# A change to a kernel

A Trainium2 kernel in raw Bass. Each change is traced through the code before it is run; then its result is given, and at the end why.

## The inputs

From the reference program:

~~~python
D_MODEL = 1024
BATCH = 1
SEQ = 256
DEPTH = 1
NORM_EPS = 1e-6
RWKV_HEAD = 64
RWKV_HEADS = D_MODEL // RWKV_HEAD
RWKV_DIM = RWKV_HEADS * RWKV_HEAD
DECAY_LORA = 64
ICLR_LORA = 64
GATE_LORA = 160
GN_EPS = 64e-5
RWKV_SPLIT = (RWKV_DIM, RWKV_DIM, RWKV_DIM, DECAY_LORA, ICLR_LORA, GATE_LORA)
RWKV_COLS = sum(RWKV_SPLIT)
NSA_HEAD = 64
NSA_HEADS = D_MODEL // NSA_HEAD
NSA_GROUPS = 4
NSA_HPG = NSA_HEADS // NSA_GROUPS
NSA_KV = NSA_GROUPS * NSA_HEAD
CMP_BLOCK = 32
CMP_STRIDE = 16
CMP_HIDDEN = 128
SLC_BLOCK = 64
N_SELECT = 16
WINDOW = 512
Q_BLOCK = 128
NSA_SPLIT = (NSA_HEADS * NSA_HEAD,) + (NSA_KV,) * 6 + (3 * NSA_HEADS,)
NSA_COLS = sum(NSA_SPLIT)
GATE_COLS = 2 * D_MODEL
IN_COLS = RWKV_COLS + NSA_COLS + GATE_COLS
D_FF = ((8 * D_MODEL // 3 + 255) // 256) * 256
CONV_W = 3
NEG_INF = -1e30
TINY = 1e-30
FORCE = 1e9
DEPTH_2 = 2
BLOCK = 128
EPS = 1e-6
HEAD_DIM = 64
SB_HEADS = 8
SW_HEADS = 8
SW_KV_HEADS = 2
SW_GROUP = SW_HEADS // SW_KV_HEADS
def setup_inputs(seed=0):
    out = dict(first_inputs(seed))
    for name, value in second_inputs(seed + 1).items():
        if name != "x":
            out[name + "_2"] = value
    return out
def setup_inputs(seed=0):
    import zlib
    import numpy as np
    out = dict(_drawn_inputs(seed))
    spreads = {}
    factors = {'rwkv_ln_b': 3.568,
     'cmp_pos_k': 8.0,
     'ffn_conv_b': 3.046,
     'attn_norm_2': 6.861,
     'ffn_norm_2': 4.414,
     'even_sinks_2': 8.0,
     'mla_q_norm_2': 8.0,
     'mla_kv_norm_2': 8.0,
     'final_norm_2': 2.842}
    for name, (base, spread) in spreads.items():
        noise = np.random.default_rng([zlib.crc32(name.encode()), seed]).standard_normal(out[name].shape)
        drawn = base * np.exp(spread * noise) if base else spread * noise
        out[name] = __import__('jax').numpy.asarray(drawn.astype(out[name].dtype))
    for name, factor in factors.items():
        out[name] = (out[name] * factor).astype(out[name].dtype)
    return out
~~~

## The kernel

This version passes the check below. Parts that the changes do not touch are left out, as marked.

~~~python
from contextlib import ExitStack
import math
import numpy as np
import concourse.bass as bass
from concourse import mybir
F32 = mybir.dt.float32
F32R = mybir.dt.float32r
I32 = mybir.dt.int32
ALU = mybir.AluOpType
ACT = mybir.ActivationFunctionType
AX = mybir.AxisListType.X
P = 128
S = 256
D = 1024
KT = D // P
NB = S // P
HD = 64
H = D // HD
PAIRS = H // 2
CH = 64
NC = S // CH
GROUPS = 4
HPG = H // GROUPS
N_CMP = (S - 32) // 16 + 1
SB_HEADS = 8
SW_HEADS = 8
Q_RANK, KV_RANK, ROPE = 384, 256, 32
F_FF = 2816
FT = F_FF // P
RING = 4
UNIT = 2048
# ... lines 32 to 34 left out
SCALE = HD ** -0.5
# ... lines 36 to 43 left out
U = {}
N_UNITS = 0
for _name, _n in PLAN:
    U[_name] = N_UNITS
# ... lines 48 to 60 left out
N_SMALL = 0
# ... lines 62 to 69 left out
def build(nc, ins, out):
    weights, aux_d, const_d, small_d, rows_d, swbias_d, x_d, pos_d = ins
    with ExitStack() as ctx:
        def sb(name, shape, dt=F32):
            return ctx.enter_context(nc.sbuf_tensor(name, shape, dt))
        def sem(name):
            return ctx.enter_context(nc.semaphore(name))
        ps = [ctx.enter_context(nc.psum_tensor(f"ps{i}", [P, 512], F32)) for i in range(8)]
        ring = sb("ring", [P, RING, UNIT])
        x = sb("x", [P, NB, D])
        xn = sb("xn", [P, NB, D])
        hT = sb("hT", [P, KT, S])
        oT = sb("oT", [P, KT, S])
        cst = sb("cst", [P, N_CONST])
# ... lines 84 to 90 stand in the diff
        sc = sb("sc", [P, 2, KEYS])
        pT = sb("pT", [P, 2, KEYS])
        mx = sb("mx", [P, 2, 8])
# ... lines 94 to 97 left out
        w_hi, w_lo = sb("w_hi", [P, 2, UNIT], F32R), sb("w_lo", [P, 2, UNIT], F32R)
        h_hi, h_lo = sb("h_hi", [P, KT, S], F32R), sb("h_lo", [P, KT, S], F32R)
# ... lines 100 to 113 left out
        def small(name):
            return sml[:, SO[name][0]:SO[name][1]]
        ident = const("ident")
# ... lines 117 to 197 left out
        unit_done = sem("unit_done")
# ... lines 199 to 202 left out
        out_done = sem("out_done")
        phases = {}
        def phase_end(e):
            phases[id(e)] = phases.get(id(e), 0) + 1
            e.drain().then_inc(phase, 1)
            e.wait_ge(phase, 4 * phases[id(e)])
        def arrived(e, u, i=0, step=RING):
            assert step == RING
            e.wait_ge(slot_full[u % RING], 16 * (u // RING + 1) + 16 * i)
        norms = ["mix", "ffn0", "attn1", "ffn1", "attn2", "ffn2"]
        sq_ready = sem("sq_ready")
        root_ready = sem("root_ready")
# ... lines 215 to 220 stand in the diff
        zs_ready, mixed, cum_ready, exp_ready = map(sem, ("zs_ready", "mixed", "cum_ready", "exp_ready"))
        nrm_ready, bkar_ready, gram, p0_ready = map(sem, ("nrm_ready", "bkar_ready", "gram", "p0_ready"))
        shift_ready = sem("shift_ready")
        q0_mm, q0_ready = sem("q0_mm"), sem("q0_ready")
        pow_mm, pq_ready, z_mm, z_ready = map(sem, ("pow_mm", "pq_ready", "z_mm", "z_ready"))
        r_mm, r_ready, u_mm, u_ready = map(sem, ("r_mm", "r_ready", "u_mm", "u_ready"))
        ds_mm, state_ready = sem("ds_mm"), sem("state_ready")
        y_mm, y_ready, mean_mm, yq_ready, var_mm = map(sem, ("y_mm", "y_ready", "mean_mm", "yq_ready", "var_mm"))
        rstd_root, rwkv_tail = sem("rstd_root"), sem("rwkv_tail")
# ... lines 230 to 240 left out
        ga_ready, gb_done, gb_ready, m_ready, sq2_ready, sum_ready, root2_ready, post_done = map(sem, (
            "ga_ready", "gb_done", "gb_ready", "m_ready", "sq2_ready", "sum_ready", "root2_ready", "post_done"))
        ff_copied, ff_conv, ff_tanh, ff_free, ff_act = map(sem, (
            "ff_copied", "ff_conv", "ff_tanh", "ff_free", "ff_act"))
        w_hi_d, w_hi_p, w_lo_d, w_lo_p, h_hi_ready, act_split = map(sem, (
# ... lines 246 to 249 left out
        for name, n in (("ffn0", FU), ("even", 9), ("even_out", 4), ("ffn1", FU), ("mla", 3), ("mla_out", 4),
# ... lines 251 to 256 stand in the diff
                for j in range(1, 5):
# ... lines 258 to 264 left out
        WH = UNIT // 2
        e_lo, e_hi, v_out = map(sem, ("e_lo", "e_hi", "v_out"))
# ... lines 267 to 269 left out
        apart = sem("apart")
        swb_in, rope_pos, final_ready = map(sem, ("swb_in", "rope_pos", "final_ready"))
# ... lines 272 to 278 left out
        def _(sp):
            sp.dma_start(x[:], x_d).then_inc(params_in, 16)
            sp.dma_start(cst[:], const_d).then_inc(params_in, 16)
            sp.dma_start(sml[:], small_d).then_inc(params_in, 16)
            for u in range(RING):
                sp.dma_start(ring[:, u, :], weights[u]).then_inc(slot_full[u], 16)
            groups = N_UNITS // RING
            with sp.Fori(1, groups) as i:
                for j in range(RING):
                    sp.wait_ge(unit_done, i * RING + (j - RING + 1))
                    sp.dma_start(ring[:, j, :], weights[i * RING + j]).then_inc(slot_full[j], 16)
# ... lines 290 to 295 stand in the diff
                w = ring[:, u % RING, :].rearrange("p (k c) -> p k c", k=KT)
                for k in range(keys):
                    m = pe.matmul(dst, w[:, k, tile * P:tile * P + width], rhs[:, k, :],
# ... lines 299 to 305 left out
            def transposes(src):
                pe.wait_ge(xn_ready, n_norm.setdefault("pe", 0) + 1)
                n_norm["pe"] += 1
                for k in range(KT):
                    for b in range(NB):
                        m = pe.transpose(ps[4 + k // 2][:, (k % 2) * S + b * P:(k % 2) * S + b * P + P],
                                         src[:, b, k * P:(k + 1) * P], ident)
                    if k % 2:
                        m.then_inc(tr_ready, 1)
            def t_rows(u0, lhs, n_units, i=0):
# ... lines 316 to 328 stand in the diff
                        pe.wait_ge(gb_done, n - 1)
                    u = U["gate_b"] + n
                    arrived(pe, u)
# ... lines 332 to 340 left out
            def attention(insts, n0, fill=iter(()), rate=(0, 0)):
                N = len(insts)
                for s in range(N + 2):
# ... lines 344 to 360 left out
                    if s >= 2:
# ... lines 362 to 365 left out
                        pe.matmul(o[:, 0:HD], pT[:, t % 2, 0:P], values(0), start=True, stop=True)
# ... lines 367 to 390 stand in the diff
                    unit(j, FT // 4)
# ... lines 392 to 417 stand in the diff
            pe.wait_ge(params_in, 48)
# ... lines 419 to 637 left out
            for m in range(4):
                if m >= 2:
                    pe.wait_ge(m_ready, m - 1)
# ... lines 641 to 663 stand in the diff
                m = split_product(ps[2][:, b * P:(b + 1) * P],
                                  [([t[:, k, b * P:(b + 1) * P] for t in h], [t[:, k, P:2 * P] for t in w])
                                   for k in range(KT)])
# ... lines 667 to 673 stand in the diff
                                      first=n == 0, last=n == 1)
# ... lines 675 to 684 left out
                           for h in range(4)], SW0 + 4 * i)
# ... lines 686 to 701 stand in the diff
# ... lines 702 to 748 left out
# ... lines 749 to 760 stand in the diff
                act.drain()
                for b in range(NB):
                    m = act.activation(xn[:, b, :], src[:, b, :], ACT.Square, accum_out=stat[:, b:b + 1])
                m.then_inc(sq_ready, 1)
                act.drain()
                act.activation(stat[:, 2:4], stat[:, 0:2], ACT.Sqrt, bias=stat[:, 7:8],
                               scale=1.0 / D).then_inc(root_ready, 1)
# ... lines 768 to 778 left out
            def take_mixer(n):
                act.wait_ge(unit_done, U["gate_b"] + n + 1)
                dst, f = (gbT, ACT.Tanh) if n < 4 else (mT, ACT.Copy)
                act.activation(dst[:, 2 * (n % 4):2 * (n % 4) + 2, :].rearrange("p a t -> p (a t)"), ps[6 + n % 2][:], f,
                               scale=0.5 if n < 4 else 1.0).then_inc(gb_done, 1)
            def exponentials(N, n0, before=lambda s: None):
                for s in range(N):
                    before(s)
                    act.wait_ge(max_ready, n0 + s + 1)
                    act.activation(sc[:, s % 2, 0:P], sc[:, s % 2, 0:P], ACT.Exp, bias=mx[:, s % 2, 2:3],
                                   accum_out=mx[:, s % 2, 4:5])
                    act.activation(sc[:, s % 2, P:KEYS], sc[:, s % 2, P:KEYS], ACT.Exp, bias=mx[:, s % 2, 3:4],
# ... lines 791 to 802 stand in the diff
                for q in range(4):
                    act.wait_ge(tr_ready, 4 * n + q + 1)
                    for k in (2 * q, 2 * q + 1):
                        m = act.activation(h_hi[:, k, :], ps[4 + q][:, (k % 2) * S:(k % 2 + 1) * S],
                                           ACT.Copy, scale=1.0 if gain is None else gain[:, k:k + 1])
# ... lines 808 to 816 stand in the diff
                split_unit(u0, 1)
                split_input(None)
# ... lines 819 to 971 left out
            for s in sorted(due):
                if s >= 4 * HPG * 2:
                    for n in due[s]:
# ... lines 975 to 993 stand in the diff
                src = ps[m % 2][0:HD, :].rearrange("p (a t) -> p a t", a=2)
                dst = (qa, qa, ka, ka, qb, qb, kb)[m]
                if m < 6:
                    act.activation(dst[0:HD, 4 * (m % 2):4 * (m % 2) + 4:2, :], src, ACT.Copy,
                                   scale=1.0 if m in (2, 3) else SCALE).then_inc(e_lo, 1)
                else:
                    act.activation(kb[0:HD, 0, :], src[:, 0, :], ACT.Copy).then_inc(e_lo, 1)
# ... lines 1001 to 1019 left out
            def sink_exponentials(n0):
                for s in range(4):
                    act.wait_ge(max_ready, n0 + s + 1)
                    act.activation(sc[:, s % 2, 0:P], sc[:, s % 2, 0:P], ACT.Exp, bias=mx[:, s % 2, 2:3],
                                   accum_out=mx[:, s % 2, 4:5])
                    act.activation(sc[:, s % 2, P:KEYS], sc[:, s % 2, P:KEYS], ACT.Exp, bias=mx[:, s % 2, 3:4],
                                   accum_out=mx[:, s % 2, 5:6])
                    act.activation(mx[:, s % 2, 6:8], mx[:, s % 2, 2:4], ACT.Exp,
                                   bias=sink_st[:, s % 2:s % 2 + 1]).then_inc(p_ready, 1)
            with act.Fori(0, 2) as i:
                sink_exponentials(SW0 + 4 * i)
# ... lines 1031 to 1045 stand in the diff
                    split_unit(U["mla_down"], 2)
                for t in range(2):
# ... lines 1048 to 1050 left out
                    dst = cq[:, k, :] if k < 3 else ckv[:, k - 3, :]
# ... lines 1052 to 1063 left out
            for t in range(8):
                act.wait_ge(m_ev, H + t + 1)
                act.activation(kmT[0:HD, 2 * t, :], ps[t % 2][0:HD, 0:S], ACT.Copy).then_inc(k_lo, 1)
# ... lines 1067 to 1070 left out
            with act.Fori(0, 4) as i:
                exponentials(4, MLA0 + 4 * i)
# ... lines 1073 to 1085 stand in the diff
                n = n_norm.setdefault("dve", 0)
                n_norm["dve"] += 1
                r = n_norm['root'] = n_norm.get('root', 0) + 1
                dve.wait_ge(root_ready, r)
                dve.reciprocal(stat[:, 4:6], stat[:, 2:4])
                dve.drain()
                for b in range(NB):
                    m = dve.tensor_scalar(xn[:, b, :], src[:, b, :], stat[:, 4 + b:5 + b], None, ALU.mult)
                m.then_inc(xn_ready, 1)
# ... lines 1095 to 1104 left out
            def attention(N, n0, finish, sink=None, middle=None):
                for s in range(N + 2):
# ... lines 1107 to 1135 left out
                    if s >= 2:
                        t = s - 2
                        dve.drain()
# ... lines 1139 to 1161 stand in the diff
                    dve.wait_ge(h_hi_ready, 4 * (n - 1) + q + 1)
                    for k in (2 * q, 2 * q + 1):
                        src = ps[4 + q][:, (k % 2) * S:(k % 2 + 1) * S]
                        if gain is None:
                            dve.tensor_tensor(h_lo[:, k, :], src, h_hi[:, k, :].bitcast(F32), ALU.subtract)
                        else:
                            dve.scalar_tensor_tensor(h_lo[:, k, :], src, gain[:, k:k + 1],
# ... lines 1169 to 1181 stand in the diff
                split_input(None)
            def ffn_units(u0, n_ffn, body, tail=None):
# ... lines 1184 to 1212 left out
            def ffn_act(u0, n_ffn):
                ffn_units(u0, n_ffn, lambda j, i: gated(n_ffn, j, i, ps[j % 4][:, 0:S], ps[j % 4][:, S:2 * S]))
            dve.drain().then_inc(max_ready, HEAD0)
# ... lines 1216 to 1221 stand in the diff
            dve.memset(lz, 0.0)
# ... lines 1223 to 1454 left out
            for m in range(4):
                dve.wait_ge(unit_done, U["branch_b"] + m + 1)
                two = slice(2 * m, 2 * m + 2)
# ... lines 1458 to 1482 stand in the diff
                src = ps[m % 2][HD:P, :].rearrange("p (a t) -> p a t", a=2)
                dst = (qa, qa, ka, ka, qb, qb, kb)[m]
# ... lines 1485 to 1523 left out
            prepare_out(U["even_out"], "even_out")
# ... lines 1525 to 1549 stand in the diff
            dve.drain()
# ... lines 1551 to 1608 left out
            prepare_out(U["mla_out"], "mla_out")
# ... lines 1610 to 1641 stand in the diff
                    pool.wait_ge(ff_act, 4 + n_ffn * FT + m + 1)
                    pool.sem_inc(apart, 1)
                    pool.tensor_copy(a_hi[:, m, :], act_f[:, j % 2, :])
                    pool.drain()
                    pool.tensor_tensor(a_lo[:, m, :], act_f[:, j % 2, :], a_hi[:, m, :].bitcast(F32),
                                       ALU.subtract).then_inc(act_split, 1)
                if n_ffn == 0:
                    in_steps(pool, lambda j, i: split_unit(u0, f"ffn{n_ffn}", j + 2, i), split_act)
                else:
                    def step(j, i):
                        split_unit(u0, f"ffn{n_ffn}", j + 2, i)
                        split_act(j, i)
# ... lines 1654 to 1659 stand in the diff
            pool.drain().then_inc(act_split, 2)
# ... lines 1661 to 1697 left out
            def stage(N, n0, query, bias):
                for s in range(N):
# ... lines 1700 to 1704 left out
                    pool.sem_inc(apart, 1)
                    bias(s, j).then_inc(b_staged, 1)
# ... lines 1707 to 1710 left out
            pool.dma_start(grow[:], rows_d[0:1, :].broadcast_to((P, D))).then_inc(row_in, 16)
            pool.wait_ge(gb_done, 8)
# ... lines 1713 to 1729 stand in the diff
                for s in range(4):
                    pool.wait_ge(s_mm, SB0 + 4 * i + s - 1)
                    pool.sem_inc(apart, 1)
# ... lines 1733 to 1736 left out
            with pool.Fori(0, 2) as i:
# ... lines 1738 to 1742 left out
                for s in range(4):
                    j = s % 2
                    pool.wait_ge(s_mm, SW0 + 4 * i + s - 1)
                    pool.sem_inc(apart, 1)
                    pool.tensor_copy(q_st[0:HD, j, :], qb[0:HD, 4 * i + s, :]).then_inc(q_staged, 1)
                    pool.wait_ge(p_ready, SW0 + 4 * i + s - 1)
                    pool.sem_inc(apart, 1)
                    bias(s, j).then_inc(b_staged, 1)
# ... lines 1751 to 1763 stand in the diff
# ... lines 1764 to 1768 left out
            with pool.Fori(0, 4) as i:
                for s in range(4):
                    pool.wait_ge(s_mm, MLA0 + 4 * i + s - 1)
                    pool.sem_inc(apart, 1)
                    pool.tensor_copy(q_st[0:HD + ROPE, s % 2, :], qm[0:HD + ROPE, 4 * i + s, :]).then_inc(q_staged, 1)
# ... lines 1774 to 1787 stand in the diff
# ... lines 1788 to 1824 left out
    cols = lambda a: a.reshape(-1, P).T
# ... lines 1826 to 1897 left out
    small = np.zeros((P, N_SMALL), np.float32)
# ... lines 1899 to 1938 left out
~~~

## The check

Each version is built for the chip and then run in the instruction-level simulator with its race detector on. The run must end, and the outputs must be finite and agree with the reference within bounds. A version can fail by a data race, a semaphore race, a deadlock, NaN or inf, wrong values, a read of memory that it has not written, or a refusal by the build. The simulator fills memory that was never written with NaN and refuses most reads of bytes that still belong to an earlier tile.

## Change 1, to the kernel above

~~~diff
--- before.py
+++ after.py
@@ -84,7 +84,7 @@
         sml = sb("sml", [P, N_SMALL])
         grow = sb("grow", [P, D])
         pos_i = sb("pos_i", [P, S], I32)
-        stat = sb("stat", [P, 8])
+        stat = sb("stat", [P, 20])
         gates = sb("gates", [P, NB, 48])
         q_st = sb("q_st", [P, 2, S])
         b_st = sb("b_st", [P, 2, KEYS])
@@ -215,6 +215,9 @@
         xn_ready = sem("xn_ready")
         tr_ready = sem("tr_ready")
         tr_free = sem("tr_free")
+        rows_mm, x_ready, row_sq, row_rstd, post_sq, post_rstd, xn_dve, xn_act, xT_mm, hi_out, lo_out = map(sem, (
+            "rows_mm", "x_ready", "row_sq", "row_rstd", "post_sq", "post_rstd", "xn_dve", "xn_act", "xT_mm",
+            "hi_out", "lo_out"))
         n_norm = {}
         lora_mm, lora_free, staged, pair_done = map(sem, ("lora_mm", "lora_free", "staged", "pair_done"))
         lora_up, lora_out, kk2_ready, knorm = map(sem, ("lora_up", "lora_out", "kk2_ready", "knorm"))
@@ -251,6 +254,9 @@
                         ("ffn2", FU)):
             SPLIT[name] = n_split
             n_split += n
+        odd_first = (U["even_f"], U["mla_down"])
+        def half_of(u0, m):
+            return (m + (u0 in odd_first)) % 2
         def in_steps(e, step, tail=None):
             step(0, 0)
             with e.Fori(0, (FT - 2) // 4) as i:
@@ -290,6 +296,10 @@
             for u in range(groups * RING, N_UNITS):
                 sp.wait_ge(unit_done, u - RING + 1)
                 sp.dma_start(ring[:, u % RING, :], weights[u]).then_inc(slot_full[u % RING], 16)
+            for b in range(NB):
+                sp.wait_ge(final_ready, 2 * b + 2)
+                sp.dma_start(out[:, b, :], xn[:, b, :]).then_inc(out_done, 16)
+            sp.wait_ge(out_done, 32)
         @block.tensor
         def _(pe):
             def f_tile(dst, u, tile, rhs, keys=KT, width=P, inc=None, i=0):
@@ -316,13 +326,31 @@
                 for n in range(n_units):
                     arrived(pe, u0 + n)
                     w = ring[:, (u0 + n) % RING, :].rearrange("p (k c) -> p k c", k=2)
-                    for k in range(2):
-                        for b in range(NB):
-                            for hf in range(2):
+                    last = n == n_units - 1
+                    for b in range(NB):
+                        for hf in range(2):
+                            for k in range(2):
                                 m = pe.matmul(ps[4 + 2 * b + hf][:], lhs[:, 2 * n + k, b * P:(b + 1) * P],
                                               w[:, k, hf * 512:(hf + 1) * 512],
-                                              start=n == 0 and k == 0, stop=n == n_units - 1 and k == 1)
-                    m.then_inc(unit_done, 1)
+                                              start=n == 0 and k == 0, stop=last and k == 1)
+                            if last:
+                                m.then_inc(rows_mm, 1)
+                    if last:
+                        pe.drain().then_inc(unit_done, 1)
+                    else:
+                        m.then_inc(unit_done, 1)
+            def normed(r):
+                for b in range(NB):
+                    pe.wait_ge(xn_dve, 3 * r + 2 * b + 1)
+                    if b == 0:
+                        pe.wait_ge(xn_dve, 3 * r + 2)
+                    for k in range(KT):
+                        if b == 1 and k == KT // 2:
+                            pe.wait_ge(xn_act, r + 1)
+                        m = pe.transpose(ps[k // 2][:, (k % 2) * S + b * P:(k % 2) * S + b * P + P],
+                                         xn[:, b, k * P:(k + 1) * P], ident)
+                        if b == 1 and k % 2:
+                            m.then_inc(xT_mm, 1)
             def mixer_dense():
                 for n in range(8):
                     if n >= 2:
@@ -367,24 +395,36 @@
                         pe.matmul(o[:, HD:2 * HD], pT[:, t % 2, P:2 * P], values(0), start=True, stop=False)
                         pe.matmul(o[:, HD:2 * HD], pT[:, t % 2, 2 * P:3 * P], values(1), start=False,
                                   stop=True).then_inc(o_mm, 1)
-            def split_product(dst, pairs, first=True, last=True):
-                terms = [(l[a], r[b]) for a, b in ((0, 0), (0, 1), (1, 0)) for l, r in pairs]
-                for n, (l, r) in enumerate(terms):
-                    m = pe.matmul(dst, l, r, start=first and n == 0, stop=last and n == len(terms) - 1)
+            def split_product(dst, pairs, first=True, last=True, before=None):
+                for n, (l, r) in enumerate(pairs):
+                    for a, b in ((0, 0), (0, 1), (1, 0)):
+                        if before is not None and a == b:
+                            before(n)
+                        m = pe.matmul(dst, l[a], r[b], start=first and n == 0 and a == b,
+                                      stop=last and n == len(pairs) - 1 and a == 1)
                 return m
+            def input_ready(r):
+                def wait(k):
+                    if k % 2 == 0:
+                        pe.wait_ge(lo_out, 4 * r + k // 2 + 1)
+                return wait
             def ffn_up(u0, n_ffn):
                 w = [t[:].rearrange("p s (k c) -> p s k c", k=KT) for t in (w_hi, w_lo)]
                 h = (h_hi, h_lo)
-                def unit(j, i):
+                def unit(j, i, before=None):
                     pe.wait_ge(ff_act if n_ffn else ff_free, 4 + n_ffn * FT + 4 * i + j - 3)
                     pe.wait_ge(w_lo_d, SPLIT[f"ffn{n_ffn}"] + 4 * i + j + 1)
                     pe.wait_ge(w_lo_p, SPLIT[f"ffn{n_ffn}"] + 4 * i + j + 1)
                     for tile in range(2):
                         m = split_product(ps[j][:, tile * S:(tile + 1) * S],
                                           [([t[:, j % 2, k, tile * P:(tile + 1) * P] for t in w],
-                                            [t[:, k, :] for t in h]) for k in range(KT)])
+                                            [t[:, k, :] for t in h]) for k in range(KT)],
+                                          before=before if tile == 0 else None)
                     m.then_inc(unit_done, 1)
-                with pe.Fori(0, FT // 4) as i:
+                unit(0, 0, before=input_ready(2 * n_ffn))
+                for j in range(1, 4):
+                    unit(j, 0)
+                with pe.Fori(1, FT // 4) as i:
                     for j in range(4):
                         unit(j, i)
                 for j in range(FT % 4):
@@ -392,26 +432,33 @@
             def unit_split(name, m):
                 pe.wait_ge(w_lo_d, SPLIT[name] + m + 1)
                 pe.wait_ge(w_lo_p, SPLIT[name] + m + 1)
-            def split_f_unit(bank, name, m):
+            def split_f_unit(bank, name, m, before=None):
                 unit_split(name, m)
                 w = [t[:].rearrange("p s (k c) -> p s k c", k=KT) for t in (w_hi, w_lo)]
                 for tile in range(2):
                     ins = split_product(bank[:, tile * S:(tile + 1) * S],
-                                        [([t[:, m % 2, k, tile * P:(tile + 1) * P] for t in w],
-                                          [t[:, k, :] for t in (h_hi, h_lo)]) for k in range(KT)])
+                                        [([t[:, (m + 1) % 2, k, tile * P:(tile + 1) * P] for t in w],
+                                          [t[:, k, :] for t in (h_hi, h_lo)]) for k in range(KT)],
+                                        before=before if tile == 0 else None)
                 ins.then_inc(unit_done, 1)
             def split_rows(name, m0, lhs, n_units, before=lambda n: None):
                 w = [t[:].rearrange("p s (k c) -> p s k c", k=2) for t in (w_hi, w_lo)]
                 for n in range(n_units):
                     before(n)
                     unit_split(name, m0 + n)
+                    done = n == n_units - 1
                     for b in range(NB):
                         for hf in range(2):
                             m = split_product(ps[4 + 2 * b + hf][:],
                                               [([t[:, 2 * n + k, b * P:(b + 1) * P] for t in lhs],
                                                 [t[:, n % 2, k, hf * 512:(hf + 1) * 512] for t in w])
-                                               for k in range(2)], first=n == 0, last=n == n_units - 1)
-                    m.then_inc(unit_done, 1)
+                                               for k in range(2)], first=n == 0, last=done)
+                            if done:
+                                m.then_inc(rows_mm, 1)
+                    if done:
+                        pe.drain().then_inc(unit_done, 1)
+                    else:
+                        m.then_inc(unit_done, 1)
             def ffn_down(n_ffn):
                 split_rows(f"ffn{n_ffn}", FT, (a_hi, a_lo), FT // 2,
                            lambda n: pe.wait_ge(act_split, 2 + n_ffn * FT + 2 * n + 2))
@@ -641,23 +688,19 @@
                 f_unit(ps[m % 2], U["branch_b"] + m, oT)
             pe.wait_ge(m_ready, 4)
             t_rows(U["w_out"], mT, 4)
-            phase_end(pe)
-            transposes(xn)
-            phase_end(pe)
+            normed(0)
             ffn_up(U["up0"], 0)
             ffn_down(0)
-            phase_end(pe)
-            transposes(xn)
-            phase_end(pe)
+            normed(1)
             for m in range(6):
                 if m >= 2:
                     pe.wait_ge(e_lo, m - 1)
                     pe.wait_ge(e_hi, m - 1)
-                split_f_unit(ps[m % 2], "even", m)
+                split_f_unit(ps[m % 2], "even", m, input_ready(1) if m == 0 else None)
             pe.wait_ge(e_lo, 5)
             pe.wait_ge(e_hi, 5)
             unit_split("even", 6)
-            w = [t[:, 0, :].rearrange("p (k c) -> p k c", k=KT) for t in (w_hi, w_lo)]
+            w = [t[:, 1, :].rearrange("p (k c) -> p k c", k=KT) for t in (w_hi, w_lo)]
             h = (h_hi, h_lo)
             split_product(ps[0][:, 0:S], [([t[:, k, 0:P] for t in w], [t[:, k, :] for t in h]) for k in range(KT)])
             for b in range(NB):
@@ -667,7 +710,7 @@
             m.then_inc(unit_done, 1)
             for n in range(2):
                 unit_split("even", 7 + n)
-                w = [t[:, 1 - n, :].rearrange("p (k c) -> p k c", k=4) for t in (w_hi, w_lo)]
+                w = [t[:, n, :].rearrange("p (k c) -> p k c", k=4) for t in (w_hi, w_lo)]
                 for b in range(NB):
                     m = split_product(ps[4 + b][:], [([t[:, 4 * n + k, b * P:(b + 1) * P] for t in h],
                                                       [t[:, k, :] for t in w]) for k in range(4)],
@@ -686,16 +729,12 @@
             transposes(xn)
             phase_end(pe)
             split_rows("even_out", 0, (h_hi, h_lo), 4)
-            phase_end(pe)
-            transposes(xn)
-            phase_end(pe)
+            normed(2)
             ffn_up(U["up1"], 1)
             ffn_down(1)
-            phase_end(pe)
-            transposes(xn)
-            phase_end(pe)
+            normed(3)
             for m in range(3):
-                split_f_unit(ps[m], "mla", m)
+                split_f_unit(ps[m], "mla", m, input_ready(3) if m == 0 else None)
             pe.wait_ge(m_sq, 1)
             for k in range(3):
                 pe.matmul(ps[4][:, 0:S], ones, csq[:, k, :], start=k == 0, stop=k == 2)
@@ -749,12 +788,9 @@
             transposes(xn)
             phase_end(pe)
             split_rows("mla_out", 0, (h_hi, h_lo), 4)
-            phase_end(pe)
-            transposes(xn)
-            phase_end(pe)
+            normed(4)
             ffn_up(U["up2"], 2)
             ffn_down(2)
-            phase_end(pe)
         @block.scalar
         def _(act):
             def square_rows(src):
@@ -791,12 +827,32 @@
                                    accum_out=mx[:, s % 2, 5:6]).then_inc(p_ready, 1)
             def square_post(n_post):
                 for q in range(4):
-                    m = act.activation(xn[:, q // 2, (q % 2) * 512:(q % 2 + 1) * 512], ps[4 + q][:], ACT.Square,
-                                       accum_out=mx[:, 0, q:q + 1])
-                m.then_inc(sq2_ready, 1)
-                act.wait_ge(sum_ready, n_post + 1)
-                act.activation(stat[:, 2:4], stat[:, 0:2], ACT.Sqrt, bias=stat[:, 7:8],
-                               scale=1.0 / D).then_inc(root2_ready, 1)
+                    act.wait_ge(rows_mm, 4 * n_post + q + 1)
+                    act.activation(xn[:, q // 2, (q % 2) * 512:(q % 2 + 1) * 512], ps[4 + q][:], ACT.Square,
+                                   scale=1.0 / 32, accum_out=stat[:, 8 + q:9 + q]).then_inc(post_sq, 1)
+            def square_x(r):
+                for q in range(4):
+                    act.wait_ge(x_ready, 4 * r + q + 1)
+                    act.activation(xn[:, q // 2, (q % 2) * 512:(q % 2 + 1) * 512],
+                                   x[:, q // 2, (q % 2) * 512:(q % 2 + 1) * 512], ACT.Square,
+                                   scale=1.0 / 32, accum_out=stat[:, 12 + q:13 + q]).then_inc(row_sq, 1)
+            def boundary(r, u_next, gain, n_post=None):
+                act.wait_ge(unit_done, u_next - 1)
+                split_unit(u_next, 0)
+                if n_post is not None:
+                    square_post(n_post)
+                square_x(r)
+                act.wait_ge(row_rstd, 2 * r + 2)
+                act.activation(xn[:, 1, 512:D], x[:, 1, 512:D], ACT.Copy,
+                               scale=stat[:, 5:6]).then_inc(xn_act, 1)
+                act.wait_ge(unit_done, u_next)
+                for q in range(4):
+                    act.wait_ge(xT_mm, 4 * r + q + 1)
+                    for k in (2 * q, 2 * q + 1):
+                        m = act.activation(h_hi[:, k, :], ps[q][:, (k % 2) * S:(k % 2 + 1) * S],
+                                           ACT.Copy, scale=gain[:, k:k + 1])
+                    m.then_inc(hi_out, 1)
+                split_unit(u_next, 1)
             def split_input(gain):
                 n = n_norm.setdefault("act", 0)
                 n_norm["act"] += 1
@@ -808,9 +864,9 @@
                     m.then_inc(h_hi_ready, 1)
             def split_unit(u0, m, i=0):
                 arrived(act, u0 + m, i)
-                act.activation(w_hi[:, m % 2, WH:], ring[:, (u0 + m) % RING, WH:],
+                act.activation(w_hi[:, half_of(u0, m), WH:], ring[:, (u0 + m) % RING, WH:],
                                ACT.Copy).then_inc(w_hi_p, 1)
-                act.activation(w_hi[:, m % 2, 0:WH], ring[:, (u0 + m) % RING, 0:WH],
+                act.activation(w_hi[:, half_of(u0, m), 0:WH], ring[:, (u0 + m) % RING, 0:WH],
                                ACT.Copy).then_inc(w_hi_d, 1)
             def prepare_out(u0):
                 split_unit(u0, 0)
@@ -975,19 +1031,10 @@
                         take_mixer(n)
             evacuate_even(oT, None)
             phase_end(act)
-            act.wait_ge(unit_done, U["w_out"] + 4)
-            square_post(0)
-            phase_end(act)
-            square_rows(x)
-            split_input(small("g_ffn"))
-            phase_end(act)
+            act.wait_ge(m_ready, 4)
+            boundary(0, U["up0"], small("g_ffn"), n_post=0)
             ffn_conv(U["up0"])
-            act.wait_ge(unit_done, U["down0"] + FT // 2)
-            square_post(1)
-            phase_end(act)
-            square_rows(x)
-            split_input(small("g_attn2")[:, 0:KT])
-            phase_end(act)
+            boundary(1, U["even_f"], small("g_attn2")[:, 0:KT], n_post=1)
             for m in range(7):
                 act.wait_ge(unit_done, U["even_f"] + m + 1)
                 split_unit(U["even_f"], m + 2)
@@ -1031,15 +1078,9 @@
             prepare_out(U["even_out"])
             phase_end(act)
             rest_of(U["even_out"], 4)
-            phase_end(act)
-            square_rows(x)
-            split_input(small("g_ffn2")[:, 0:KT])
-            phase_end(act)
+            boundary(2, U["up1"], small("g_ffn2")[:, 0:KT])
             ffn_tanh(U["up1"], 1)
-            phase_end(act)
-            square_rows(x)
-            split_input(small("g_attn2")[:, KT:2 * KT])
-            phase_end(act)
+            boundary(3, U["mla_down"], small("g_attn2")[:, KT:2 * KT])
             for m in range(3):
                 act.wait_ge(unit_done, U["mla_down"] + m + 1)
                 if m == 0:
@@ -1073,13 +1114,9 @@
             prepare_out(U["mla_out"])
             phase_end(act)
             rest_of(U["mla_out"], 4)
-            phase_end(act)
-            square_rows(x)
-            split_input(small("g_ffn2")[:, KT:2 * KT])
-            phase_end(act)
+            boundary(4, U["up2"], small("g_ffn2")[:, KT:2 * KT])
             ffn_tanh(U["up2"], 2)
-            phase_end(act)
-            square_rows(x)
+            square_x(5)
         @block.vector
         def _(dve):
             def normalise(src):
@@ -1139,23 +1176,40 @@
                         dve.wait_ge(o_mm, n0 + t + 1)
                         finish(t, ps[4 + t % 2])
                 dve.drain()
-            def post_norm(n_post, n_sq):
-                dve.wait_ge(sq2_ready, n_post + 1)
-                dve.tensor_tensor(stat[:, 0:2], mx[:, 0, 0:4:2], mx[:, 0, 1:4:2], ALU.add).then_inc(sum_ready, 1)
-                dve.wait_ge(root2_ready, n_post + 1)
-                dve.reciprocal(stat[:, 4:6], stat[:, 2:4])
+            def post_norm(n_post):
                 dve.wait_ge(row_in, 16 * (n_post + 1))
-                dve.drain()
+                for b in range(NB):
+                    dve.wait_ge(post_rstd, 2 * n_post + b + 1)
+                    for q in (2 * b, 2 * b + 1):
+                        cols = slice((q % 2) * 512, (q % 2 + 1) * 512)
+                        dve.scalar_tensor_tensor(xn[:, b, cols], ps[4 + q][:], stat[:, 2 + b:3 + b],
+                                                 grow[:, cols], ALU.mult, ALU.mult)
+                    for q in (2 * b, 2 * b + 1):
+                        cols = slice((q % 2) * 512, (q % 2 + 1) * 512)
+                        dve.drain()
+                        dve.tensor_tensor(x[:, b, cols], x[:, b, cols], xn[:, b, cols], ALU.add).then_inc(x_ready, 1)
+            def add_rows(r):
                 for q in range(4):
                     cols = slice((q % 2) * 512, (q % 2 + 1) * 512)
-                    dve.scalar_tensor_tensor(xn[:, q // 2, cols], ps[4 + q][:], stat[:, 4 + q // 2:5 + q // 2],
-                                             grow[:, cols], ALU.mult, ALU.mult)
-                dve.drain()
-                dve.tensor_tensor(x[:], x[:], xn[:], ALU.add)
-            def add_rows():
+                    dve.wait_ge(rows_mm, 4 * r + q + 1)
+                    dve.tensor_tensor(x[:, q // 2, cols], ps[4 + q][:], x[:, q // 2, cols],
+                                      ALU.add).then_inc(x_ready, 1)
+            def boundary(r, u_next, name, gain):
+                dve.wait_ge(row_rstd, 2 * r + 1)
+                for hf in range(2):
+                    dve.tensor_scalar(xn[:, 0, hf * 512:(hf + 1) * 512], x[:, 0, hf * 512:(hf + 1) * 512],
+                                      stat[:, 4:5], None, ALU.mult).then_inc(xn_dve, 1)
+                dve.wait_ge(row_rstd, 2 * r + 2)
+                dve.tensor_scalar(xn[:, 1, 0:512], x[:, 1, 0:512], stat[:, 5:6], None, ALU.mult).then_inc(xn_dve, 1)
+                split_unit(u_next, name, 0)
                 for q in range(4):
-                    cols = slice((q % 2) * 512, (q % 2 + 1) * 512)
-                    dve.tensor_tensor(x[:, q // 2, cols], ps[4 + q][:], x[:, q // 2, cols], ALU.add)
+                    dve.wait_ge(hi_out, 4 * r + q + 1)
+                    for k in (2 * q, 2 * q + 1):
+                        m = dve.scalar_tensor_tensor(h_lo[:, k, :], ps[q][:, (k % 2) * S:(k % 2 + 1) * S],
+                                                     gain[:, k:k + 1], h_hi[:, k, :].bitcast(F32),
+                                                     ALU.mult, ALU.subtract)
+                    m.then_inc(lo_out, 1)
+                split_unit(u_next, name, 1)
             def split_input(gain):
                 n = n_norm["dve_split"] = n_norm.get("dve_split", 0) + 1
                 for q in range(4):
@@ -1169,13 +1223,8 @@
                                                      h_hi[:, k, :].bitcast(F32), ALU.mult, ALU.subtract)
             def split_unit(u0, name, m, i=0):
                 dve.wait_ge(w_hi_d, SPLIT[name] + 4 * i + m + 1)
-                dve.tensor_tensor(w_lo[:, m % 2, 0:WH], ring[:, (u0 + m) % RING, 0:WH],
-                                  w_hi[:, m % 2, 0:WH].bitcast(F32), ALU.subtract).then_inc(w_lo_d, 1)
-            def first_units(u0):
-                for m in range(2):
-                    arrived(dve, u0 + m)
-                    dve.tensor_copy(w_hi[:, m, WH:], ring[:, (u0 + m) % RING, WH:]).then_inc(w_hi_p, 1)
-                    dve.tensor_copy(w_hi[:, m, 0:WH], ring[:, (u0 + m) % RING, 0:WH]).then_inc(w_hi_d, 1)
+                dve.tensor_tensor(w_lo[:, half_of(u0, m), 0:WH], ring[:, (u0 + m) % RING, 0:WH],
+                                  w_hi[:, half_of(u0, m), 0:WH].bitcast(F32), ALU.subtract).then_inc(w_lo_d, 1)
             def prepare_out(u0, name):
                 split_unit(u0, name, 0)
                 split_unit(u0, name, 1)
@@ -1216,6 +1265,7 @@
             dve.drain().then_inc(pt_ready, HEAD0)
             dve.drain().then_inc(ff_act, 4)
             dve.memset(stat[:, 6:7], 64e-5)
+            dve.memset(stat[:, 16:18], -0.5)
             dve.memset(stat[:, 7:8], 1e-6).then_inc(eps_ready, 1)
             dve.drain().then_inc(pair_done, 1)
             dve.drain().then_inc(mixed, 1)
@@ -1458,25 +1508,13 @@
                 dve.tensor_tensor(gbT[:, two, :], ps[m % 2][:].rearrange("p (a t) -> p a t", a=2), gbT[:, two, :], ALU.mult)
                 dve.drain()
                 dve.tensor_tensor(mT[:, two, :], mT[:, two, :], gbT[:, two, :], ALU.add).then_inc(m_ready, 1)
-            post_norm(0, 0)
-            phase_end(dve)
             for b in range(2):
                 dve.memset(uz[b], 0.0)
-            first_units(U["up0"])
-            normalise(x)
-            split_unit(U["up0"], "ffn0", 0)
-            split_unit(U["up0"], "ffn0", 1)
-            split_input(small("g_ffn"))
-            phase_end(dve)
+            post_norm(0)
+            boundary(0, U["up0"], "ffn0", small("g_ffn"))
             ffn_conv(U["up0"])
-            post_norm(1, 1)
-            phase_end(dve)
-            first_units(U["even_f"])
-            normalise(x)
-            split_unit(U["even_f"], "even", 0)
-            split_unit(U["even_f"], "even", 1)
-            split_input(small("g_attn2")[:, 0:KT])
-            phase_end(dve)
+            post_norm(1)
+            boundary(1, U["even_f"], "even", small("g_attn2")[:, 0:KT])
             for m in range(7):
                 split_unit(U["even_f"], "even", m + 2)
                 dve.wait_ge(unit_done, U["even_f"] + m + 1)
@@ -1525,25 +1563,11 @@
             phase_end(dve)
             for m in (2, 3):
                 split_unit(U["even_out"], "even_out", m)
-            dve.wait_ge(unit_done, U["even_out"] + 4)
-            add_rows()
-            phase_end(dve)
-            first_units(U["up1"])
-            normalise(x)
-            split_unit(U["up1"], "ffn1", 0)
-            split_unit(U["up1"], "ffn1", 1)
-            split_input(small("g_ffn2")[:, 0:KT])
-            phase_end(dve)
+            add_rows(2)
+            boundary(2, U["up1"], "ffn1", small("g_ffn2")[:, 0:KT])
             ffn_act(U["up1"], 1)
-            dve.wait_ge(unit_done, U["down1"] + FT // 2)
-            add_rows()
-            phase_end(dve)
-            first_units(U["mla_down"])
-            normalise(x)
-            split_unit(U["mla_down"], "mla", 0)
-            split_unit(U["mla_down"], "mla", 1)
-            split_input(small("g_attn2")[:, KT:2 * KT])
-            phase_end(dve)
+            add_rows(3)
+            boundary(3, U["mla_down"], "mla", small("g_attn2")[:, KT:2 * KT])
             rope = const("rope")
             dve.wait_ge(rope_pos, 16)
             dve.tensor_copy(posf, pos_i[:])
@@ -1610,32 +1634,24 @@
             phase_end(dve)
             for m in (2, 3):
                 split_unit(U["mla_out"], "mla_out", m)
-            dve.wait_ge(unit_done, U["mla_out"] + 4)
-            add_rows()
-            phase_end(dve)
-            first_units(U["up2"])
-            normalise(x)
-            split_unit(U["up2"], "ffn2", 0)
-            split_unit(U["up2"], "ffn2", 1)
-            split_input(small("g_ffn2")[:, KT:2 * KT])
-            phase_end(dve)
+            add_rows(4)
+            boundary(4, U["up2"], "ffn2", small("g_ffn2")[:, KT:2 * KT])
             ffn_act(U["up2"], 2)
-            dve.wait_ge(unit_done, U["down2"] + FT // 2)
-            add_rows()
-            phase_end(dve)
-            normalise(x)
+            add_rows(5)
             dve.wait_ge(row_in, 48)
-            dve.drain()
             for b in range(NB):
-                m = dve.tensor_tensor(xn[:, b, :], xn[:, b, :], grow[:], ALU.mult)
-            m.then_inc(final_ready, 1)
+                dve.wait_ge(row_rstd, 10 + b + 1)
+                for hf in range(2):
+                    cols = slice(hf * 512, (hf + 1) * 512)
+                    dve.scalar_tensor_tensor(xn[:, b, cols], x[:, b, cols], stat[:, 4 + b:5 + b], grow[:, cols],
+                                             ALU.mult, ALU.mult).then_inc(final_ready, 1)
         @block.gpsimd
         def _(pool):
             def split_unit(u0, name, m, i=0):
                 pool.wait_ge(w_hi_p, SPLIT[name] + 4 * i + m + 1)
                 pool.sem_inc(apart, 1)
-                pool.tensor_tensor(w_lo[:, m % 2, WH:], ring[:, (u0 + m) % RING, WH:],
-                                   w_hi[:, m % 2, WH:].bitcast(F32), ALU.subtract).then_inc(w_lo_p, 1)
+                pool.tensor_tensor(w_lo[:, half_of(u0, m), WH:], ring[:, (u0 + m) % RING, WH:],
+                                   w_hi[:, half_of(u0, m), WH:].bitcast(F32), ALU.subtract).then_inc(w_lo_p, 1)
             def ffn_units(u0, n_ffn):
                 def split_act(j, i):
                     m = 4 * i + j
@@ -1654,6 +1670,24 @@
                     in_steps(pool, step)
                 for m in range(FT, FU - 2):
                     split_unit(u0, f"ffn{n_ffn}", m + 2)
+            def root_post(n_post):
+                for b in range(NB):
+                    pool.wait_ge(post_sq, 4 * n_post + 2 * b + 2)
+                    pool.sem_inc(apart, 1)
+                    pool.tensor_scalar(stat[:, 2 + b:3 + b], stat[:, 8 + 2 * b:9 + 2 * b],
+                                       stat[:, 9 + 2 * b:10 + 2 * b], 1e-6, ALU.add, ALU.add)
+                    pool.drain()
+                    pool.tensor_tensor(stat[:, 2 + b:3 + b], stat[:, 2 + b:3 + b], stat[:, 16:17],
+                                       ALU.pow).then_inc(post_rstd, 1)
+            def root_x(r):
+                for b in range(NB):
+                    pool.wait_ge(row_sq, 4 * r + 2 * b + 2)
+                    pool.sem_inc(apart, 1)
+                    pool.tensor_scalar(stat[:, 4 + b:5 + b], stat[:, 12 + 2 * b:13 + 2 * b],
+                                       stat[:, 13 + 2 * b:14 + 2 * b], 1e-6, ALU.add, ALU.add)
+                    pool.drain()
+                    pool.tensor_tensor(stat[:, 4 + b:5 + b], stat[:, 4 + b:5 + b], stat[:, 16:17],
+                                       ALU.pow).then_inc(row_rstd, 1)
             def split_units(u0, name, *units):
                 for m in units:
                     split_unit(u0, name, m)
@@ -1713,17 +1747,19 @@
             for k in range(KT):
                 m = pool.tensor_scalar(gbT[:, k, :], gbT[:, k, :], 0.5, 0.5, ALU.mult, ALU.add)
             m.then_inc(gb_ready, 1)
-            phase_end(pool)
-            split_units(U["up0"], "ffn0", 0, 1)
+            split_units(U["up0"], "ffn0", 0)
+            root_post(0)
+            root_x(0)
+            split_units(U["up0"], "ffn0", 1)
             pool.dma_start(grow[:], rows_d[1:2, :].broadcast_to((P, D))).then_inc(row_in, 16)
-            phase_end(pool)
             ffn_units(U["up0"], 0)
-            phase_end(pool)
-            split_units(U["even_f"], "even", 0, 1)
+            split_units(U["even_f"], "even", 0)
+            root_post(1)
+            root_x(1)
+            split_units(U["even_f"], "even", 1)
             pool.dma_start(grow[:], rows_d[2:3, :].broadcast_to((P, D))).then_inc(row_in, 16)
             pool.dma_start(pos_i[:], pos_d.broadcast_to((P, S))).then_inc(rope_pos, 16)
             pool.dma_start(swb, swbias_d).then_inc(swb_in, 16)
-            phase_end(pool)
             split_units(U["even_f"], "even", *range(2, 9))
             phase_end(pool)
             with pool.Fori(0, 2) as i:
@@ -1751,13 +1787,13 @@
             split_units(U["even_out"], "even_out", 0, 1)
             phase_end(pool)
             split_units(U["even_out"], "even_out", 2, 3)
-            phase_end(pool)
-            split_units(U["up1"], "ffn1", 0, 1)
-            phase_end(pool)
+            split_units(U["up1"], "ffn1", 0)
+            root_x(2)
+            split_units(U["up1"], "ffn1", 1)
             ffn_units(U["up1"], 1)
-            phase_end(pool)
-            split_units(U["mla_down"], "mla", 0, 1)
-            phase_end(pool)
+            split_units(U["mla_down"], "mla", 0)
+            root_x(3)
+            split_units(U["mla_down"], "mla", 1)
             split_units(U["mla_down"], "mla", 2)
             pool.wait_ge(kr_ready, 1)
             for h in range(H):
@@ -1774,14 +1810,11 @@
             split_units(U["mla_out"], "mla_out", 0, 1)
             phase_end(pool)
             split_units(U["mla_out"], "mla_out", 2, 3)
-            phase_end(pool)
-            split_units(U["up2"], "ffn2", 0, 1)
-            phase_end(pool)
+            split_units(U["up2"], "ffn2", 0)
+            root_x(4)
+            split_units(U["up2"], "ffn2", 1)
             ffn_units(U["up2"], 2)
-            phase_end(pool)
-            pool.wait_ge(final_ready, 1)
-            pool.dma_start(out, xn[:]).then_inc(out_done, 16)
-            pool.wait_ge(out_done, 16)
+            root_x(5)
 def _tiles(w, c0, c1):
     return w[:, c0:c1].reshape(w.shape[0] // P, P, c1 - c0).transpose(1, 0, 2)
 def _constants():
~~~

### Trace

1. Hunks in order.
- `stat` grows from 8 to 20 columns.
- Eleven semaphores are added.
- `half_of` gives the `w_hi`/`w_lo` half, flipped for `even_f` and `mla_down`.
- SP now stores the output in two DMAs.
- `t_rows` reorders its loops and increments `rows_mm` per bank (4..7). `normed` transposes into banks 0..3.
- `split_product` interleaves its terms and takes a `before`. `ffn_up` peels trip 0. `split_f_unit`, `split_rows` and the even slices change halves or increments.
- PE, ACT, DVE and Pool replace phases with `normed`, `boundary`, `post_norm`, `add_rows`, `root_post` and `root_x`.
- `first_units` goes. The `uz` memset moves ahead of `post_norm(0)`. The final scaling changes.

2. Do the removed `phase_end` calls balance, since each waits for 4 times its count? PE drops 4 around ffn0, 4 around ffn1 and 3 around ffn2. ACT drops 4, 4, 3; DVE drops 4, 4, 3; Pool drops 4, 4, 3. All lose 11, so the later barriers still line up.

3. Halves. An FFN has 22 up units and 11 down units, so m = 32 is last and uses half 0. For `even_f`, m=0 gives half (0+1)%2 = 1. ACT first does `act.wait_ge(unit_done, u_next - 1)`, so m=31, the last user of half 1, is finished. Even unit 6 lies in half 1, and PE reads `t[:, 1, :]`. Units 7 and 8 lie in halves 0 and 1, and PE reads `t[:, n, :]`. For mla, m=2 goes to half 1 after unit 0 is done. `even_out` and `mla_out` end with m=3 in half 1, and the next FFN starts in half 0 once m=2 is done. Unit 1 follows `act.wait_ge(unit_done, u_next)`. The `w_lo` writers wait on `w_hi_d` and `w_hi_p`, so they inherit these waits.

4. `split_product`: `start` holds only for n==0 with (0,0), the sole case of a==b. `stop` holds for the last pair at (1,0). Every term is issued once. In a bank of two tiles, tile 0 finishes before tile 1 starts; `first_mm` clears bits and not data, as the Trainium skill's PSUM page states. `t_rows` keeps one open group per bank, with start at n=0, k=0.

5. `rows_mm` rises 4 per row product: w_out 0, down0 1, even_out 2, down1 3, mla_out 4, down2 5. `square_post(0/1)` waits for `4 * n_post + q + 1`; `add_rows(2..5)` waits for `4 * r + q + 1`. Could ACT's read of bank 4 meet PE's writes? PE is then on bank 5 or later. DVE reads banks 4 and 5 after `post_rstd`, which needs `post_sq` at 4n+2; ACT is by then on 6 and 7. No two engines share a bank.

6. `xn` during a boundary, r=0. ACT squares PSUM into `xn`; DVE overwrites row block b only after `post_rstd` 2n+b+1. DVE drains, adds, and increments `x_ready`; ACT's `square_x` waits for `4 * r + q + 1` before reusing that quarter. DVE's normalising writes need `row_rstd` 1, hence `row_sq` 2. For b=1 both ACT and DVE need 2, hence `row_sq` 4. DVE writes columns 0:512 and ACT writes 512:1024, so they are disjoint. `normed` waits for `xn_dve` 1, 2, then 3, and `xn_act` 1 before k=4 of b=1. For r=5 the final DVE waits are 11 and 12, matching `10 + b + 1`.

7. Banks 0..3. Is a bank read while PE writes it? `xT_mm` increments at b=1 with k odd, when bank k//2 is complete. ACT reads bank q after `xT_mm` 4r+q+1, DVE after `hi_out` 4r+q+1. The first product writes bank 0 after `lo_out` 4r+1, which follows both reads. Its k=6 needs 4r+4, so banks 1..3 are free for the next units. `input_ready` gets 0, 2, 4 for the FFNs, 1 for even and 3 for mla.

8. `h_hi` is the left operand of `even_out`. ACT writes it only after `unit_done` reaches `u_next`, now incremented from `pe.drain()`, so the readers have finished. `h_lo` follows through `hi_out`.

9. Scalars. The scale 1/32 squared is 1/1024, so two half sums give the mean. Pool adds them and 1e-6, drains, then raises to -0.5 from `stat[:, 16:17]`, set by DVE early with many barriers between. All operands are SBUF fp32, legal for GpSimd. The Trainium skill does not say whether `pow` is accepted there in `tensor_tensor`. Rewrites of columns 8..15 follow the chain `row_rstd` or `post_rstd` back to ACT. DVE's reads of columns 2..5 end before the next round through `x_ready`.

10. `grow` is reloaded after Pool's `root_x(0)`, which needs `row_sq` 4 and so `x_ready` 4; all DVE reads of it are over. Waits of 16, 32 and 48 each come before the next reload can start, or after the last. SP waits for `final_ready` 2 and 4 of four increments, and `out_done` 32 is the full total.

11. Is there a cycle? ACT does split 0, squares, `row_rstd`, transposes, split 1. Pool does split 0, roots, split 1. DVE does the adds, normalises, split 0, `h_lo`, split 1. PE's unit 0 needs only split 0 and `lo_out`. Each wait looks to an earlier stage, so progress is made.

12. Do the remaining users of `tr_ready` and `h_hi_ready` still count right? Each removed `transposes` drops one `normalise` and one `split_input` on ACT and DVE. The Python counters in `n_norm` fall together, so the pairs in `prepare_out` stay matched.

13. Aliases. `uz` is now zeroed while PE may read `mT` for w_out, and `xn` is written while PE finishes the last down unit with `a_hi`. The definitions of `uz`, `mT` and `a_hi` are left out. `dve.memset(uz[b], 0.0)` follows the wait for `branch_b` + 4, so only `mT` and the ring remain in PE's use. No printed line shows an overlap.

14. Weighing: no printed line gives a fault. The riskiest access is bank 0 being rewritten by the first product during the input split; `pe.wait_ge(lo_out, 4 * r + k // 2 + 1)` closes it. Remaining doubt lies in a hidden alias of `uz` or `a_hi`, which would be a data race, and in `pow` on Pool. The forecast is a pass.

Verdict before the run: it passes the check (chance of passing: 78 in 100).

### Result

The version passed the check. It also gave the right result on a Trainium2 chip.

## Why change 1 passed

A near version failed with a data race:

~~~text
RaceCondition: Single-core race (core 0)
WRITE(w_hi) without proper synchronization with prior op READ(w_hi) which is Pool instruction #229, but this WRITE is only synchronized with Pool instructions through #228.
Prior Instruction I-10555 :  PL TensorTensor out=[dt.float32r@w_lo_set+1024:[[4096, 128], [1, 1024]]] in=[dt.float32@ring_set+3072:[[8192, 128], [1, 1024]], dt.float32@w_hi_set+1024:[[4096, 128], [1, 1024]]] op=AluOpType.subtract  update:S[w_lo_p]++1
[cut]
~~~

From that version to this one:

~~~diff
--- before.py
+++ after.py
@@ -255,4 +255,7 @@
             SPLIT[name] = n_split
             n_split += n
+        odd_first = (U["even_f"], U["mla_down"])
+        def half_of(u0, m):
+            return (m + (u0 in odd_first)) % 2
         def in_steps(e, step, tail=None):
             step(0, 0)
@@ -435,5 +438,5 @@
                 for tile in range(2):
                     ins = split_product(bank[:, tile * S:(tile + 1) * S],
-                                        [([t[:, m % 2, k, tile * P:(tile + 1) * P] for t in w],
+                                        [([t[:, (m + 1) % 2, k, tile * P:(tile + 1) * P] for t in w],
                                           [t[:, k, :] for t in (h_hi, h_lo)]) for k in range(KT)],
                                         before=before if tile == 0 else None)
@@ -698,5 +701,5 @@
             pe.wait_ge(e_hi, 5)
             unit_split("even", 6)
-            w = [t[:, 0, :].rearrange("p (k c) -> p k c", k=KT) for t in (w_hi, w_lo)]
+            w = [t[:, 1, :].rearrange("p (k c) -> p k c", k=KT) for t in (w_hi, w_lo)]
             h = (h_hi, h_lo)
             split_product(ps[0][:, 0:S], [([t[:, k, 0:P] for t in w], [t[:, k, :] for t in h]) for k in range(KT)])
@@ -708,5 +711,5 @@
             for n in range(2):
                 unit_split("even", 7 + n)
-                w = [t[:, 1 - n, :].rearrange("p (k c) -> p k c", k=4) for t in (w_hi, w_lo)]
+                w = [t[:, n, :].rearrange("p (k c) -> p k c", k=4) for t in (w_hi, w_lo)]
                 for b in range(NB):
                     m = split_product(ps[4 + b][:], [([t[:, 4 * n + k, b * P:(b + 1) * P] for t in h],
@@ -862,7 +865,7 @@
             def split_unit(u0, m, i=0):
                 arrived(act, u0 + m, i)
-                act.activation(w_hi[:, m % 2, WH:], ring[:, (u0 + m) % RING, WH:],
+                act.activation(w_hi[:, half_of(u0, m), WH:], ring[:, (u0 + m) % RING, WH:],
                                ACT.Copy).then_inc(w_hi_p, 1)
-                act.activation(w_hi[:, m % 2, 0:WH], ring[:, (u0 + m) % RING, 0:WH],
+                act.activation(w_hi[:, half_of(u0, m), 0:WH], ring[:, (u0 + m) % RING, 0:WH],
                                ACT.Copy).then_inc(w_hi_d, 1)
             def prepare_out(u0):
@@ -1221,6 +1224,6 @@
             def split_unit(u0, name, m, i=0):
                 dve.wait_ge(w_hi_d, SPLIT[name] + 4 * i + m + 1)
-                dve.tensor_tensor(w_lo[:, m % 2, 0:WH], ring[:, (u0 + m) % RING, 0:WH],
-                                  w_hi[:, m % 2, 0:WH].bitcast(F32), ALU.subtract).then_inc(w_lo_d, 1)
+                dve.tensor_tensor(w_lo[:, half_of(u0, m), 0:WH], ring[:, (u0 + m) % RING, 0:WH],
+                                  w_hi[:, half_of(u0, m), 0:WH].bitcast(F32), ALU.subtract).then_inc(w_lo_d, 1)
             def prepare_out(u0, name):
                 split_unit(u0, name, 0)
@@ -1648,6 +1651,6 @@
                 pool.wait_ge(w_hi_p, SPLIT[name] + 4 * i + m + 1)
                 pool.sem_inc(apart, 1)
-                pool.tensor_tensor(w_lo[:, m % 2, WH:], ring[:, (u0 + m) % RING, WH:],
-                                   w_hi[:, m % 2, WH:].bitcast(F32), ALU.subtract).then_inc(w_lo_p, 1)
+                pool.tensor_tensor(w_lo[:, half_of(u0, m), WH:], ring[:, (u0 + m) % RING, WH:],
+                                   w_hi[:, half_of(u0, m), WH:].bitcast(F32), ALU.subtract).then_inc(w_lo_p, 1)
             def ffn_units(u0, n_ffn):
                 def split_act(j, i):
~~~

The easiest break is in `boundary`. There `split_unit(u_next, 0)` overwrites half of `w_hi` after only `act.wait_ge(unit_done, u_next - 1)`. That count covers every unit but the last of the product before.

An FFN's last unit is m = 32, in half 0. Its PE and Pool reads of `w_hi` are not covered. The last unit that is covered, m = 31, used half 1. For `even_f` and `mla_down`, `half_of` gives (0 + 1) % 2 = 1, so ACT writes the half that m = 31 used. PE waited on that unit's `w_lo_p` and `w_lo_d`, so its `unit_done` also orders Pool's and DVE's reads.

The near version used `m % 2`, hence half 0. Its message names a Pool subtract reading `w_hi_set+1024`: with a half 2048 wide, that is the upper part of half 0. The later WRITE was ordered through Pool #228 only, not #229. The write's own instruction is cut from the message; it is likely the ACT copy of `even_f` unit 0.

The rule comes from code and message: a wait one unit short frees only the half that the last unit does not use. After `even_out` and `mla_out` the last unit is m = 3 in half 1, so the following FFN may start in half 0 unflipped. PE's reads moved with the flip: `(m + 1) % 2`, `t[:, 1, :]` and `t[:, n, :]`.

The trace in hindsight. The forecast was right. Step 3 decided it: it took the wait on `u_next - 1`, found m = 31 as last user of half 1, and put `even_f` unit 0 there. Step 14 ranked bank 0 as the riskiest access, while the near version's run broke on the `w_hi` half closed in step 3. The result settles for the simulator the hidden aliases of step 13, and the `pow` on Pool of step 9 for build and values; the chip run also gave the right result. Step 3 rested on the left-out `PLAN` order for which unit precedes each product; step 13 rested on left-out definitions.

To carry over. When barriers give way to a wait that leaves the last unit of a two-half buffer unfinished, compute the parity of that last unit and of the next first unit at every boundary, and check that the readers' half index moved with the writers'.
